# Software-pipelining the GLA chunk loop: next-chunk decay factors and one gate block moved into idle gaps on DVE, ACT and PE

A Trainium2 kernel in raw Bass, reviewed for correctness before it was run.

## The reference

~~~python
import jax, jax.numpy as jnp
from jax import lax
import numpy as np
D_MODEL = 1024
BATCH = 1
SEQ = 1024
DEPTH = 1
DEC_BATCH = 8
DEC_SEQ = 4
PAST_LEN = 8192
PAGE_SIZE = 128
D_CONV = D_MODEL // 2
CONV_WIDTH = 31
GLA_HEADS = 4
GLA_DK = D_MODEL // 8
GLA_DV = D_MODEL // 4
GLA_RANK = 16
GLA_GATE_NORM = 16.0
GLA_CHUNK = 16
QK_W = GLA_HEADS * GLA_DK
V_W = GLA_HEADS * GLA_DV
N_GROUPS = 4
EXPERTS_PER_GROUP = 8
N_EXPERTS = N_GROUPS * EXPERTS_PER_GROUP
TOP_K = 2
D_EXPERT = D_MODEL // 2
ROUTE_BLOCK = 128
EPS = 1e-6
IN_SPLITS = (2 * D_CONV, QK_W, QK_W, V_W, V_W, GLA_RANK, D_MODEL, D_MODEL)
IN_WIDTH = sum(IN_SPLITS)
kernel_name = "hybrid_conv_gla_hiermoe_step"
def rms_norm(x, g):
    xf = x.astype(jnp.float32)
    y = xf * lax.rsqrt(jnp.mean(xf * xf, axis=-1, keepdims=True) + EPS)
    return (y * g.astype(jnp.float32)).astype(x.dtype)
def conformer_conv(u_in, buf, conv_dw, conv_db, ln_g, ln_b, w_pw):
    a, b = jnp.split(u_in, 2, axis=-1)
    u = a * jax.nn.sigmoid(b)
    full = jnp.concatenate([buf.astype(u.dtype), u], axis=1)
    y = lax.conv_general_dilated(full, conv_dw[:, None, :].astype(u.dtype), window_strides=(1,),
                                 padding='VALID', dimension_numbers=('NWC', 'WIO', 'NWC'),
                                 feature_group_count=D_CONV) + conv_db
    yf = y.astype(jnp.float32)
    mu = jnp.mean(yf, axis=-1, keepdims=True)
    var = jnp.mean(jnp.square(yf - mu), axis=-1, keepdims=True)
    yn = ((yf - mu) * lax.rsqrt(var + EPS) * ln_g + ln_b).astype(u.dtype)
    out = jax.nn.silu(yn) @ w_pw
    return out, full[:, -(CONV_WIDTH - 1):]
def gla_recurrence(q, k, v, log_a, s0, chunk):
    B, L = q.shape[:2]
    n = L // chunk
    def to_chunks(t):
        return t.astype(jnp.float32).reshape(B, n, chunk, GLA_HEADS, t.shape[-1]).transpose(1, 0, 3, 2, 4)
    qc, kc, vc, gc = to_chunks(q), to_chunks(k), to_chunks(v), to_chunks(log_a)
    causal = jnp.tril(jnp.ones((chunk, chunk), dtype=bool))[:, :, None]
    def step(s, inp):
        q_, k_, v_, g_ = inp
        b = jnp.cumsum(g_, axis=2)
        o_inter = jnp.einsum('bhtk,bhkv->bhtv', q_ * jnp.exp(b), s)
        diff = b[:, :, :, None, :] - b[:, :, None, :, :]
        decay = jnp.exp(jnp.where(causal, diff, -jnp.inf))
        att = jnp.einsum('bhtk,bhsk,bhtsk->bhts', q_, k_, decay)
        o = o_inter + jnp.einsum('bhts,bhsv->bhtv', att, v_)
        b_last = b[:, :, -1:, :]
        s_new = jnp.exp(b_last[:, :, 0, :])[..., None] * s + jnp.einsum(
            'bhsk,bhsv->bhkv', k_ * jnp.exp(b_last - b), v_)
        return s_new, o
    s_fin, o = lax.scan(step, s0.astype(jnp.float32), (qc, kc, vc, gc))
    o = o.transpose(1, 0, 3, 2, 4).reshape(B, L, GLA_HEADS, GLA_DV)
    return o, s_fin
def hier_moe(x, w_rg, b_rg, w_re, b_re, w_g, w_u, w_d):
    shp = x.shape
    xt = x.reshape(-1, D_MODEL)
    T = xt.shape[0]
    xf = xt.astype(jnp.float32)
    p_group = jax.nn.softmax(xf @ w_rg.astype(jnp.float32) + b_rg.astype(jnp.float32), axis=-1)
    g_idx = jnp.argmax(p_group, axis=-1)
    p_sel = jnp.take_along_axis(p_group, g_idx[:, None], axis=1)
    e_logits = (xf @ w_re.astype(jnp.float32) + b_re.astype(jnp.float32)).reshape(T, N_GROUPS, EXPERTS_PER_GROUP)
    e_logits = jnp.take_along_axis(e_logits, g_idx[:, None, None], axis=1)[:, 0]
    top_v, top_i = lax.top_k(e_logits, TOP_K)
    w_pair = p_sel * jax.nn.softmax(top_v, axis=-1)
    eid = (g_idx[:, None] * EXPERTS_PER_GROUP + top_i).reshape(-1).astype(jnp.int32)
    tok = jnp.arange(T * TOP_K, dtype=jnp.int32) // TOP_K
    wt = w_pair.reshape(-1)
    order = jnp.argsort(eid)
    eid_s, tok_s, wt_s = eid[order], tok[order], wt[order]
    counts = jnp.bincount(eid, length=N_EXPERTS)
    padded = (counts + ROUTE_BLOCK - 1) // ROUTE_BLOCK * ROUTE_BLOCK
    raw_start = jnp.cumsum(counts) - counts
    pad_end = jnp.cumsum(padded)
    pad_start = pad_end - padded
    dest = pad_start[eid_s] + (jnp.arange(T * TOP_K, dtype=jnp.int32) - raw_start[eid_s])
    n_blocks = -(-(T * TOP_K) // ROUTE_BLOCK) + N_EXPERTS
    n_rows = n_blocks * ROUTE_BLOCK
    row_tok = jnp.zeros((n_rows,), jnp.int32).at[dest].set(tok_s)
    row_wt = jnp.zeros((n_rows,), jnp.float32).at[dest].set(wt_s)
    block_e = jnp.minimum(jnp.searchsorted(pad_end, jnp.arange(n_blocks) * ROUTE_BLOCK, side='right'),
                          N_EXPERTS - 1)
    xb = xt[row_tok].reshape(n_blocks, ROUTE_BLOCK, D_MODEL)
    def expert_block(args):
        xblk, e = args
        hidden = jax.nn.silu(xblk @ w_g[e]) * (xblk @ w_u[e])
        return hidden @ w_d[e]
    yb = lax.map(expert_block, (xb, block_e))
    y = jax.ops.segment_sum(yb.reshape(n_rows, D_MODEL).astype(jnp.float32) * row_wt[:, None],
                            row_tok, num_segments=T)
    return y.astype(x.dtype).reshape(shp)
def decoder_layer(x, conv_buf, gla_s, norm_mix, w_in, b_gates, w_gla_gate_up, b_gla_gate_up,
                  conv_dw, conv_db, conv_ln_g, conv_ln_b, w_conv_out, gla_norm_g, w_gla_out, w_out,
                  norm_ffn, w_router_group, b_router_group, w_router_expert, b_router_expert,
                  w_expert_gate, w_expert_up, w_expert_down):
    B, L, _ = x.shape
    hn = rms_norm(x, norm_mix)
    proj = hn @ w_in
    split_points = np.cumsum(np.array(IN_SPLITS))[:-1].tolist()
    u_glu, q, k, v, r, a_low, gate_c, gate_g = jnp.split(proj, split_points, axis=-1)
    conv_out, new_buf = conformer_conv(u_glu, conv_buf, conv_dw, conv_db, conv_ln_g, conv_ln_b, w_conv_out)
    log_a = jax.nn.log_sigmoid((a_low @ w_gla_gate_up + b_gla_gate_up).astype(jnp.float32)) / GLA_GATE_NORM
    chunk = GLA_CHUNK if L % GLA_CHUNK == 0 else L
    o, new_s = gla_recurrence(q.reshape(B, L, GLA_HEADS, GLA_DK) * (GLA_DK ** -0.5),
                              k.reshape(B, L, GLA_HEADS, GLA_DK),
                              v.reshape(B, L, GLA_HEADS, GLA_DV),
                              log_a.reshape(B, L, GLA_HEADS, GLA_DK), gla_s, chunk)
    o = rms_norm(o.astype(x.dtype), gla_norm_g.reshape(GLA_HEADS, GLA_DV)).reshape(B, L, V_W)
    gla_out = (o * jax.nn.silu(r)) @ w_gla_out
    gc = jax.nn.sigmoid(gate_c + b_gates[:D_MODEL])
    gg = jax.nn.sigmoid(gate_g + b_gates[D_MODEL:])
    h = x + (gc * conv_out + gg * gla_out) @ w_out
    h = h + hier_moe(rms_norm(h, norm_ffn), w_router_group, b_router_group, w_router_expert,
                     b_router_expert, w_expert_gate, w_expert_up, w_expert_down)
    return h, new_buf.astype(x.dtype), new_s.astype(x.dtype)
def setup_inputs(seed: int = 0) -> dict:
    key = jax.random.key(seed)
    ks = jax.random.split(key, 32)
    f32 = jnp.float32
    nrm = lambda k, shape, s: jax.random.normal(k, shape, f32) * s
    L_ = DEPTH
    return {
        "x_prompt": nrm(ks[0], (BATCH, SEQ, D_MODEL), 1.0),
        "x_sample": nrm(ks[1], (DEC_BATCH, DEC_SEQ, D_MODEL), 1.0),
        "state_conv": nrm(ks[2], (L_, DEC_BATCH, CONV_WIDTH - 1, D_CONV), 0.5),
        "state_gla": nrm(ks[3], (L_, DEC_BATCH, GLA_HEADS, GLA_DK, GLA_DV), 0.3),
        "norm_mix": 1.0 + nrm(ks[4], (L_, D_MODEL), 0.02),
        "w_in": nrm(ks[5], (L_, D_MODEL, IN_WIDTH), D_MODEL ** -0.5),
        "b_gates": nrm(ks[6], (L_, 2 * D_MODEL), 0.02),
        "w_gla_gate_up": nrm(ks[7], (L_, GLA_RANK, QK_W), GLA_RANK ** -0.5),
        "b_gla_gate_up": nrm(ks[8], (L_, QK_W), 0.1),
        "conv_dw": nrm(ks[9], (L_, CONV_WIDTH, D_CONV), CONV_WIDTH ** -0.5),
        "conv_db": nrm(ks[10], (L_, D_CONV), 0.02),
        "conv_ln_g": 1.0 + nrm(ks[11], (L_, D_CONV), 0.02),
        "conv_ln_b": nrm(ks[12], (L_, D_CONV), 0.02),
        "w_conv_out": nrm(ks[13], (L_, D_CONV, D_MODEL), D_CONV ** -0.5),
        "gla_norm_g": 1.0 + nrm(ks[14], (L_, V_W), 0.02),
        "w_gla_out": nrm(ks[15], (L_, V_W, D_MODEL), V_W ** -0.5),
        "w_out": nrm(ks[16], (L_, D_MODEL, D_MODEL), D_MODEL ** -0.5),
        "norm_ffn": 1.0 + nrm(ks[17], (L_, D_MODEL), 0.02),
        "w_router_group": nrm(ks[18], (L_, D_MODEL, N_GROUPS), D_MODEL ** -0.5),
        "b_router_group": nrm(ks[19], (L_, N_GROUPS), 0.01),
        "w_router_expert": nrm(ks[20], (L_, D_MODEL, N_EXPERTS), D_MODEL ** -0.5),
        "b_router_expert": nrm(ks[21], (L_, N_EXPERTS), 0.01),
        "w_expert_gate": nrm(ks[22], (L_, N_EXPERTS, D_MODEL, D_EXPERT), D_MODEL ** -0.5),
        "w_expert_up": nrm(ks[23], (L_, N_EXPERTS, D_MODEL, D_EXPERT), D_MODEL ** -0.5),
        "w_expert_down": nrm(ks[24], (L_, N_EXPERTS, D_EXPERT, D_MODEL), D_EXPERT ** -0.5),
        "norm_final": 1.0 + nrm(ks[25], (D_MODEL,), 0.02),
    }
def reference(x_prompt, x_sample, state_conv, state_gla, norm_mix, w_in, b_gates, w_gla_gate_up,
              b_gla_gate_up, conv_dw, conv_db, conv_ln_g, conv_ln_b, w_conv_out, gla_norm_g, w_gla_out,
              w_out, norm_ffn, w_router_group, b_router_group, w_router_expert, b_router_expert,
              w_expert_gate, w_expert_up, w_expert_down, norm_final):
    hp, hs = x_prompt, x_sample
    bp = x_prompt.shape[0]
    conv_p, gla_p, conv_s, gla_s = [], [], [], []
    for l in range(DEPTH):
        params = (norm_mix[l], w_in[l], b_gates[l], w_gla_gate_up[l], b_gla_gate_up[l], conv_dw[l],
                  conv_db[l], conv_ln_g[l], conv_ln_b[l], w_conv_out[l], gla_norm_g[l], w_gla_out[l],
                  w_out[l], norm_ffn[l], w_router_group[l], b_router_group[l], w_router_expert[l],
                  b_router_expert[l], w_expert_gate[l], w_expert_up[l], w_expert_down[l])
        buf0 = jnp.zeros((bp, CONV_WIDTH - 1, D_CONV), x_prompt.dtype)
        s0 = jnp.zeros((bp, GLA_HEADS, GLA_DK, GLA_DV), jnp.float32)
        hp, cb, sb = decoder_layer(hp, buf0, s0, *params)
        conv_p.append(cb)
        gla_p.append(sb)
        hs, cb, sb = decoder_layer(hs, state_conv[l], state_gla[l], *params)
        conv_s.append(cb)
        gla_s.append(sb)
    y_prompt = rms_norm(hp, norm_final)
    y_sample = rms_norm(hs, norm_final)
    new_conv_prompt = jnp.stack(conv_p, axis=0)
    new_gla_prompt = jnp.stack(gla_p, axis=0)
    new_conv_sample = jnp.stack(conv_s, axis=0)
    new_gla_sample = jnp.stack(gla_s, axis=0)
    return (y_prompt, y_sample, new_conv_prompt, new_gla_prompt, new_conv_sample, new_gla_sample)
_drawn_inputs = setup_inputs
def setup_inputs(seed=0):
    import zlib
    import numpy as np
    out = dict(_drawn_inputs(seed))
    spreads = {}
    factors = {'b_gates': 4.414,
     'conv_ln_b': 12.061,
     'gla_norm_g': 14.589,
     'b_router_group': 13.693,
     'b_router_expert': 15.347,
     'norm_final': 22.025,
     'conv_db': 3.282,
     'conv_ln_g': 12.45,
     'norm_ffn': 4.253}
    for name, (base, spread) in spreads.items():
        noise = np.random.default_rng([zlib.crc32(name.encode()), seed]).standard_normal(out[name].shape)
        drawn = base * np.exp(spread * noise) if base else spread * noise
        out[name] = __import__('jax').numpy.asarray(drawn.astype(out[name].dtype))
    for name, factor in factors.items():
        out[name] = (out[name] * factor).astype(out[name].dtype)
    return out
~~~

## The kernel before

This version passed the check below.

Parts that the change does not touch are left out, as marked.

~~~python
from contextlib import ExitStack
import concourse.bass as bass
from concourse import mybir
F32 = mybir.dt.float32
FR = mybir.dt.float32r
I32 = mybir.dt.int32
U32 = mybir.dt.uint32
I8 = mybir.dt.int8
ALU = mybir.AluOpType
ACT = mybir.ActivationFunctionType
AX_X = mybir.AxisListType.X
P = 128
BIG = 3.0e38
EPS = 1e-6
GATE_NORM = 16.0
NO_PAIR = 4096
def hybrid_layer(nc, a, o):
    SEQ, D = a["x_prompt"].shape[1:]
    NB, NS = a["x_sample"].shape[:2]
    CW = a["conv_dw"].shape[1]
    DC = a["conv_dw"].shape[2]
    _, _, H, DK, DV = a["state_gla"].shape
    RANK = a["w_gla_gate_up"].shape[1]
    NE, _, DE = a["w_expert_gate"].shape[1:]
    NG = a["w_router_group"].shape[2]
    EG = NE // NG
    QK, VW = H * DK, H * DV
    S_T = NB * NS
    T = SEQ + S_T
    KC = D // P
    CC = DC // P
    FC = DE // P
    NCH = SEQ // P
    NT = NCH + 1
    BLK = T // 3
    LV = 7
    CAP = NT * P
    MAXX = 2 * T // (P + 1)
    NBX = NCH
    PAD = CW - 1
    UP = PAD + SEQ
    US = PAD + NS
    UW = UP + NB * US
    assert D == 1024 and T % 3 == 0 and BLK <= 512 and DK == P and DV == 256 and DE == 512
    C_B, C_Q, C_K = DC, 2 * DC, 2 * DC + QK
    C_V = C_K + QK
    C_R = C_V + VW
    C_A = C_R + VW
    C_G = C_A + RANK
# ... lines 50 to 52 left out
    qkb_scr = nc.dram_tensor("qkb_scr", [3, H, P, T], F32).ap()
    vr_scr = nc.dram_tensor("vr_scr", [2, T, VW], F32).ap()
    gate_scr = nc.dram_tensor("gate_scr", [2 * KC, P, T], F32).ap()
    h_scr = nc.dram_tensor("h_scr", [T, D], F32).ap()
    xn_scr = nc.dram_tensor("xn_scr", [T, D], F32).ap()
    y_scr = nc.dram_tensor("y_scr", [2 * T, D], F32).ap()
    slot_scr = nc.dram_tensor("slot_scr", [NE * CAP, 2], I32).ap()
    more_scr = nc.dram_tensor("more_scr", [16, 4], I32).ap()
    ctx = ExitStack()
    with ctx:
        def sb(name, shape, dt=F32):
            return ctx.enter_context(nc.sbuf_tensor(name, shape, dt))
        def sem(name):
            return ctx.enter_context(nc.semaphore(name))
        SLOT = KC * 512
# ... lines 68 to 80 left out
        O_UO = 6 * R16
        O_Y = O_UO + 4 * KC * T
        O_VR = O_Y + 4 * CC * T
        O_GW = O_VR + R16
        O_QE = O_GW + R16
        KB2 = 4 * H * P
        O_STATE = O_QE + 4 * KB2
        O_EB = O_STATE + 2 * KB2
        O_ON = O_EB + KB2
        O_ST = O_ON + 2 * KB2
# ... lines 91 to 158 left out
        banks = [ctx.enter_context(nc.psum_tensor(f"bank{i}", [P, 512], F32)) for i in range(8)]
# ... lines 160 to 289 left out
        NPROJ = 1 + H + 4 * CC
        VRJ = 4 * NT
# ... lines 292 to 320 left out
        NF = NE * NBX
# ... lines 322 to 335 left out
        W_GATE, W_UP, W_DOWN = range(3)
        RAW = (0, 2, 1)
        RAWV = [wring[:, r, :] for r in RAW]
        HALF = SLOT // 2
        def maybe(eng, more, work, other=None):
            if more is None:
                work()
# ... lines 343 to 348 left out
        def settle(eng):
            eng.sem_inc(waits_carried, 1)
        def load_w(sp, kind, e):
            w = a[("w_expert_gate", "w_expert_up", "w_expert_down")[kind]]
# ... lines 353 to 371 left out
        def pick(dve, t, r, mp):
# ... lines 373 to 378 left out
            dve.max_index(gi8[0:r, :], gm8[0:r, :], gl[0:r, :])
            dve.tensor_scalar(ngm[0:r, :], gm8[0:r, 0:1], -1.0, None, ALU.mult).then_inc(gmax_made, 1)
            dve.drain()
            dve.tensor_copy(gif[0:r, :], gi8[0:r, 0:1])
# ... lines 383 to 421 left out
        def _(sp):
# ... lines 423 to 433 left out
            with sp.Fori(1, NCH // 2) as i:
                for b in range(2):
                    sp.wait_ge(xn_made, i * 2 + b + 1)
                    sp.dma_start(xt[b], xp_flat[bass.ds(i * 256 + b * P, P), :]).then_inc(x_loaded[b], 16)
            sp.wait_ge(xn_made, NCH + 1)
            sp.dma_start(xt[0][0:S_T, :], xs_flat).then_inc(x_loaded[0], 16)
# ... lines 440 to 454 left out
            for b in range(3):
                sp.wait_ge(vr_spilled[b], 16 * VRJ // 3)
            def load_chunk(b, t0, n):
                for w in range(3):
                    sp.dma_start(qkb[b][:, w, :, 0:n], qkb_scr[w, :, :, t0].rearrange("h p t -> p h t")) \
                      .then_inc(chunk_loaded[b], 16)
                for w in range(2):
                    sp.dma_start(vrbuf[0:n, b, w, :], vr_scr[w, t0, :]).then_inc(vrc_loaded[b], 16)
            sp.wait_ge(proj_ready, 1 + H)
            for b in range(2):
# ... lines 465 to 519 left out
            with sp.Fori(0, MAXX // 2) as i:
                for b in range(2):
                    def further_loads():
# ... lines 523 to 528 left out
                        settle(sp)
                        sp.dma_start(more_col[b], slot_scr[bass.ds(at_slot, P), :]).then_inc(more_idx[b], 16)
                        for kind in (W_GATE, W_UP, W_DOWN):
                            sp.wait_ge(wL_made[kind], j * 2 + 2 * NE)
# ... lines 533 to 550 left out
        def _(pool):
# ... lines 552 to 555 left out
            pool.memset(rowmask[:, :], 1.0).then_inc(const_step, 1)
            pool.memset(eps_t, EPS).then_inc(const_step, 1)
            pool.memset(attn[:, :, :], 0.0).then_inc(const_step, 1)
            pool.wait_ge(const_step, 7)
# ... lines 560 to 623 left out
            with pool.Fori(0, NCH) as c:
                for k in range(2):
                    pool.wait_ge(gate_taken, c * 6 + (3 * k + 5))
                    pool.dma_start(gate_scr[bass.ds(c * 2 + k, 1)].rearrange("a p t -> (a p) t"), st[k]) \
                        .then_inc(st_spilled[k], 16)
# ... lines 629 to 651 left out
            for t in range(NT + 2):
# ... lines 653 to 658 left out
                if t >= 2:
                    r = rows(t - 2)
                    pool.wait_ge(slot_made, t - 1)
                    for k in range(2):
                        pool.indirect_dma_start(
                            out=slot_scr, out_offset=bass.IndirectOffsetOnAxis(ap=sloti[0:r, t - 2, k:k + 1], axis=0),
                            in_=pay[0:r, t - 2, k, :], in_offset=None).then_inc(scattered, 16)
            it = {"channel_multiplier": 0, "allow_small_or_imprecise_dtypes": True}
            pool.iota(m_base, [[CAP, NE], [P, NBX]], base=P, **it)
# ... lines 668 to 732 left out
        def _(pe):
# ... lines 734 to 761 left out
            pe.wait_ge(a_loaded, 32)
            project(0, lambda k: wal[:, k, :], lambda k: nT[:, k, :], RANK, KC)
            pe.wait_ge(taken[0], 1)
            for h in range(H):
                project(1 + h, lambda k: wup[:, h * DK:(h + 1) * DK], lambda k: alow, P, 1)
            n = 1 + H
            for s in range(4):
                pe.wait_ge(w_loaded[s % 2], 16 * (s // 2 + 1))
                for j in range(CC):
                    last = project(n, lambda k: wslot[s % 2][:, k, j * P:(j + 1) * P], lambda k: nT[:, k, :], P, KC)
                    n += 1
                pe.drain().then_inc(w_free[s % 2], 1)
# ... lines 774 to 809 left out
            pe.wait_ge(conv_made, 1)
            pe.wait_ge(vr_staged, VRJ)
            for j in range(3):
                for c in range(CC):
                    last = mm(bk[2 * j][:, 0:BLK], mean_w[:, :], ybuf[:, c, j * BLK:(j + 1) * BLK], c == 0, c == CC - 1)
                last.then_inc(mean_ready, 1)
            for j in range(3):
                pe.wait_ge(squared, j + 1)
                for c in range(CC):
                    last = mm(bk[2 * j + 1][:, 0:BLK], mean_w[:, :], sq[j % 2][:, c, :], c == 0, c == CC - 1)
                last.then_inc(var_ready, 1)
            pe.wait_ge(normed, 3)
            def gate_block(c, b, k, j):
                g = k * 3 + j
                pe.wait_ge(gate_taken, c * 6 + (g + 1))
                for q in range(KC):
                    last = mm(bk[g % 2][:, 0:BLK], gw[b][:, q, k * P:(k + 1) * P],
                              nT[:, q, j * BLK:(j + 1) * BLK], q == 0, q == KC - 1)
                last.then_inc(gate_ready, 1)
            def chunk(c, b, i):
                pe.wait_ge(gw_loaded[b], i * 16 + 16)
                for j in range(3):
                    gate_block(c, b, 0, j)
                pe.wait_ge(prep_made, c + 1)
                lv = lev.rearrange("p l (h t) -> p l h t", h=H)
                for l in range(LV + 2):
                    x = (LV + 2) * b + l
                    pe.wait_ge(lev_taken, c * (LV + 2) + (l + 1))
                    dst = bk[2 + x % 2]
                    for h in range(H):
                        if l < LV:
                            m = 64 >> l
                            right = lv[:, l, h, :].rearrange("p (n z i) -> p n z i", z=2, i=m)[:, :, 1, :]
                            last = mm(dst[:, 64 * h:64 * h + 64].rearrange("p (n i) -> p n i", i=m),
                                      lv[:, l, h, :], right, True, True)
                        elif l == LV:
                            last = mm(dst[:, P * h:P * h + P], qkb[b][:, 1, h, :], qkb[b][:, 0, h, :], True, True)
                        else:
                            last = pe.transpose(dst[:, P * h:P * h + P], kdT[:, h, :], ident[:, :])
                    last.then_inc(lev_ready, 1)
                pe.wait_ge(lev_taken, c * (LV + 2) + (LV + 4))
                pe.wait_ge(s_made, c + 1)
                pe.wait_ge(vrc_loaded[b], i * 32 + 32)
                for h in range(H):
                    dst = bk[4 + h // 2][:, DV * (h % 2):DV * (h % 2 + 1)]
                    mm(dst, attn[:, h, :], vrbuf[:, b, 0, h * DV:(h + 1) * DV], True, False)
                    last = mm(dst, qe[:, h, :], state[:, h, :], False, True)
                last.then_inc(o_ready, 1)
                for h in range(H):
                    last = mm(bk[6 + h // 2][:, DV * (h % 2):DV * (h % 2 + 1)], kdn[:, h * P:(h + 1) * P],
                              vrbuf[:, b, 0, h * DV:(h + 1) * DV], True, True)
                last.then_inc(ds_ready, 1)
                for j in range(3):
                    gate_block(c, b, 1, j)
                pe.drain().then_inc(gw_free, 1)
                o_transposes(P, c + 1)
                pe.wait_ge(oT_taken, c + 1)
            def o_transposes(r, wait):
                pe.wait_ge(on_made, wait)
                for k in range(KC):
                    last = pe.transpose(bk[4 + k // 4][:, P * (k % 4):P * (k % 4) + r],
                                        onorm[0:r, k * P:(k + 1) * P], ident[0:r, 0:r])
                last.then_inc(oT_ready, 1)
            with pe.Fori(0, NCH // 2) as i:
                for b in range(2):
                    chunk(i * 2 + b, b, i)
            NL = NCH * (LV + 2)
            R = S_T
            pe.wait_ge(prep_made, NCH + 1)
            for x, l in enumerate((LV - 2, LV - 1, LV)):
# ... lines 880 to 882 left out
                for h in range(H):
                    if l < LV:
                        w = lev.rearrange("p l (h t) -> p l h t", h=H)[:, l, h, 0:R]
                        right = w.rearrange("p (n z i) -> p n z i", z=2, i=m)[:, :, 1, :]
                        last = mm(bk[2][0:R, 16 * h:16 * h + 16].rearrange("p (n i) -> p n i", i=m), w, right,
                                  True, True)
                    else:
                        last = mm(bk[2][0:R, R * h:R * h + R], qkb[0][:, 1, h, 0:R], qkb[0][:, 0, h, 0:R],
                                  True, True)
                last.then_inc(lev_ready, 1)
            pe.wait_ge(lev_taken, NL + 2 + 3)
            for h in range(H):
                last = pe.transpose(bk[2][0:R, P * h:P * h + P], kdT[:, h, 0:R], ident[:, :])
            last.then_inc(lev_ready, 1)
            pe.wait_ge(lev_taken, NL + 2 + 4)
            pe.wait_ge(gate_taken, 2 + 6 * NCH)
            pe.wait_ge(vrc_loaded[0], 32 * (NCH // 2 + 1))
            pe.wait_ge(s_made, 1 + NCH)
            for h in range(H):
                mm(bk[4 + h][0:R, 0:DV], attn[0:R, h, 0:R], vrbuf[0:R, 0, 0, h * DV:(h + 1) * DV], True, False,
                   skip_group_check=True)
            pe.wait_ge(qem_made, 1)
            qem = lev_qem()
            kdm = lev_kdm()
            for b in range(NB):
                pe.wait_ge(s0_loaded[b % 2], 16 * (b // 2 + 1))
                s0 = vrbuf[:, 1, b % 2, :].rearrange("p (h v) -> p h v", h=H)
                for h in range(H):
                    last = mm(bk[4 + h][0:R, 0:DV], qem[:, b, h, :], s0[:, h, :], False, b == NB - 1,
                              skip_group_check=True)
                if b == NB - 1:
                    last.then_inc(o_ready, 1)
                pe.wait_ge(kdm_made, b + 1)
                if b >= 1:
                    pe.wait_ge(snew_made, b)
                for h in range(H):
                    last = mm(bk[h // 2][:, DV * (h % 2):DV * (h % 2 + 1)], kdm[b % 2][0:R, h * P:(h + 1) * P],
                              vrbuf[0:R, 0, 0, h * DV:(h + 1) * DV], True, True)
                last.then_inc(sds_ready, 1)
            pe.wait_ge(on_made, NCH + 1)
            o_transposes(R, NCH + 1)
            pe.wait_ge(oT_taken, NCH + 1)
            pe.wait_ge(snew_made, NB)
            pe.wait_ge(y_ready, 3)
            pe.wait_ge(w_loaded[0], 16 * 5)
            for j in range(KC):
                if j:
                    pe.wait_ge(conv_taken, j)
                for q in range(3):
                    for k in range(CC):
                        last = mm(bk[q][:, 0:BLK], wide[0][:, k, j * P:(j + 1) * P],
                                  ybuf[:, k, q * BLK:(q + 1) * BLK], k == 0, k == CC - 1)
                last.then_inc(conv_ready, 1)
                if j:
# ... lines 937 to 989 left out
            pe.wait_ge(slot_made, NT)
            mm(bk[7][:, 0:NE], ones[:, 0:P], macc[:, :], True, True).then_inc(count_ready, 1)
            pe.wait_ge(lists_f, 1)
            lf = lst_f.rearrange("e (s w) -> e s w", w=2)
# ... lines 994 to 1001 left out
            def mm3(out, left, right, first, stop):
# ... lines 1003 to 1005 left out
                return mm(out, ll, rh, False, stop)
            def block_products(n, b, nxt, more):
                pe.wait_ge(xe_made, n + 1)
                for kind, bank, done in ((W_GATE, bk[2], eg_done), (W_UP, bk[3], eu_done)):
# ... lines 1010 to 1046 left out
        def _(act):
# ... lines 1048 to 1051 left out
            act.sem_inc(ey_taken, 1)
            def rms_tile(b, r, i2, loaded):
                act.wait_ge(x_loaded[b], loaded)
                act.wait_ge(nT_made, i2 + 1)
                f(xn[b][0:r, :], xt[b][0:r, :], ACT.Square, accum_out=ss[b][0:r, :])
                act.drain()
                f(rstd[b][0:r, :], ss[b][0:r, :], ACT.Sqrt, scale=1.0 / D, bias=eps_t[0:r, :]).then_inc(x_rms, 1)
            for t in range(NT):
                rms_tile(t % 2, rows(t), t, t // 2 * 16 + 16)
# ... lines 1061 to 1064 left out
            for h in range(H):
# ... lines 1066 to 1072 left out
                act.drain()
                f(absz[h % 2], absz[h % 2], ACT.Exp, scale=-1.0)
                act.drain()
                f(absz[h % 2], absz[h % 2], ACT.Ln, bias=1.0).then_inc(ln_made, 1)
            for n in range(1 + H, 1 + H + CC):
                c = n - 1 - H
# ... lines 1079 to 1082 left out
            for m in range(2 * H):
# ... lines 1084 to 1087 left out
                for j in range(3):
                    last = f(st[m % 2][:, j * BLK:(j + 1) * BLK], bk[3 * (n % 2) + j][:, 0:BLK], ACT.Copy,
                             scale=float(DK) ** -0.5 if m < H else 1.0)
                last.then_inc(taken[n % 2], 1)
                act.drain().then_inc(qk_staged, 1)
            for b in range(2):
                act.wait_ge(st_spilled[b], 16 * H)
            for m in range(VRJ):
                r = rows(m % NT)
                act.wait_ge(vr_ready, m + 1)
                if m >= 3:
                    act.wait_ge(vr_spilled[m % 3], 16 * (m // 3))
                f(st3[m % 3][0:r, :], bk[m % 6][0:r, :], ACT.Copy if m < VRJ // 2 else ACT.Silu) \
                    .then_inc(vr_staged, 1)
            for b in range(3):
# ... lines 1103 to 1110 left out
            for j in range(3):
                act.wait_ge(centred, j + 1)
                if j == 2:
                    act.wait_ge(var_ready, 1)
                f(sq[j % 2], ybuf[:, :, j * BLK:(j + 1) * BLK], ACT.Square).then_inc(squared, 1)
            for j in range(3):
                act.wait_ge(var_ready, j + 1)
                f(stdb[j], bk[2 * j + 1][:, 0:BLK], ACT.Sqrt, bias=eps_t).then_inc(std_ready, 1)
            for j in range(3):
                act.wait_ge(normed, j + 1)
                for c in range(CC):
                    v = ybuf[:, c, j * BLK:(j + 1) * BLK]
                    last = f(v, v, ACT.Silu, scale=par[:, 24 + c:25 + c], bias=par[:, 28 + c:29 + c])
                last.then_inc(y_ready, 1)
            act.wait_ge(newc_out, 3 * 16)
            def gate_out(c, k, j):
                g = k * 3 + j
                act.wait_ge(gate_ready, c * 6 + (g + 1))
                if j == 0:
                    act.wait_ge(st_spilled[k], c * 16 + 16 * H)
                settle(act)
                f(st[k][:, j * BLK:(j + 1) * BLK], bk[g % 2][:, 0:BLK], ACT.Identity,
                  bias=par[:, bass.ds(c * 2 + k, 1)]).then_inc(gate_taken, 1)
            INV = 1.0 / GATE_NORM
            with act.Fori(0, NCH // 2) as i:
                for b in range(2):
                    c = act.snap(i * 2 + b)
                    for l in range(LV):
                        act.wait_ge(diff_made, c * (LV + 1) + (l + 1))
                        f(lev[:, l, :], lev[:, l, :], ACT.Exp, scale=INV).then_inc(exp_made, 1)
                        if l in (2, 5):
                            gate_out(c, 0, l // 3)
                    act.wait_ge(diff_made, c * (LV + 1) + (LV + 1))
                    f(ebuf[:, :, :], qkb[b][:, 2, :, :], ACT.Exp, scale=INV).then_inc(exp_made, 1)
                    f(kdT[:, :, :], kdT[:, :, :], ACT.Exp, scale=INV).then_inc(exp_made, 1)
                    gate_out(c, 0, 2)
                    act.wait_ge(o_ready, c + 1)
                    for h in range(H):
                        f(lev[:, h, 0:DV], bk[4 + h // 2][:, DV * (h % 2):DV * (h % 2 + 1)], ACT.Square,
                          accum_out=ss4[:, h:h + 1])
                    act.drain()
                    f(rstd4, ss4, ACT.Sqrt, scale=1.0 / DV, bias=eps_t).then_inc(o_rms, 1)
                    for j in range(3):
                        gate_out(c, 1, j)
            R = S_T
            d0, e0 = NCH * (LV + 1), NCH * (LV + 2)
            for x, l in enumerate((LV - 2, LV - 1)):
                v = lev[:, l, :].rearrange("p (h t) -> p h t", h=H)[:, :, 0:R]
                act.wait_ge(diff_made, d0 + x + 1)
                f(v, v, ACT.Exp, scale=INV).then_inc(exp_made, 1)
            act.wait_ge(diff_made, d0 + 3)
            f(ebuf[:, :, 0:R], qkb[0][:, 2, :, 0:R], ACT.Exp, scale=INV).then_inc(exp_made, 1)
            f(kdT[:, :, 0:R], kdT[:, :, 0:R], ACT.Exp, scale=INV).then_inc(exp_made, 1)
            act.wait_ge(o_ready, NCH + 1)
            for h in range(H):
                f(flat(kdT)[0:R, 0:DV], bk[4 + h][0:R, 0:DV], ACT.Square, accum_out=ss4[0:R, h:h + 1])
                act.drain()
            f(rstd4[0:R, :], ss4[0:R, :], ACT.Sqrt, scale=1.0 / DV, bias=eps_t[0:R, :]).then_inc(o_rms, 1)
            for j in range(KC):
                act.wait_ge(gates_loaded[j % 2], 32 * (j // 2 + 1))
                f(st[j % 2], st[j % 2], ACT.Sigmoid)
                f(ggate[j % 2], ggate[j % 2], ACT.Sigmoid).then_inc(gates_sig, 1)
            for t in range(NT + 1):
                if t < NT:
                    b, r = t % 2, rows(t)
                    act.wait_ge(h_made, t + 1)
                    if t >= 2:
                        act.wait_ge(h_spilled[b], 32 * (t // 2))
                        act.wait_ge(hnT_made, t - 1)
                    f(hn[b][0:r, :], hh[b][0:r, :], ACT.Square, accum_out=ss[b][0:r, :])
                    act.drain()
                    f(rstd[b][0:r, :], ss[b][0:r, :], ACT.Sqrt, scale=1.0 / D, bias=eps_t[0:r, :]) \
                        .then_inc(h_squared, 1)
                if t >= 1:
                    r = rows(t - 1)
                    act.wait_ge(gmax_made, t)
                    f(gexp[0:r, :], gl[0:r, 0:NG], ACT.Exp, bias=ngm[0:r, :], accum_out=gsum[0:r, :]) \
                        .then_inc(gsum_made, 1)
                    act.wait_ge(dtop_made, t)
                    f(etop[0:r, :], dtop[0:r, :], ACT.Exp).then_inc(etop_made, 1)
            def weight_high(kind, n):
                act.wait_ge(mw_loaded[kind], n * 16 + 16)
                for hf in range(2):
                    cs = slice(hf * HALF, (hf + 1) * HALF)
                    f(wH[kind][:, cs], RAWV[kind][:, cs], ACT.Copy).then_inc(wH_made[kind], 1)
            def x_high(n, b):
# ... lines 1197 to 1199 left out
                last.then_inc(xeH_made, 1)
            def act_block(n, b, free, nxt, more):
                act.wait_ge(eg_done, n + 1)
                f(sgate, bk[2], ACT.Silu).then_inc(sg_made, 1)
                if nxt:
                    maybe(act, more, lambda: weight_high(W_GATE, n + 1))
                act.wait_ge(hidT_ready, n + 1)
                f(hidTH[:, :, :].rearrange("p k t -> p (k t)"), bk[4], ACT.Copy).then_inc(hidTH_made, 1)
                if nxt:
                    def work():
                        x_high(n + 1, 1 - b)
# ... lines 1211 to 1236 left out
            for t in range(NT):
# ... lines 1238 to 1240 left out
                act.drain()
                f(rstd4[0:r, b:b + 1], ss4[0:r, b:b + 1], ACT.Sqrt, scale=1.0 / D, bias=eps_t[0:r, :]).then_inc(f_rms, 1)
        @block.vector
        def _(dve):
# ... lines 1245 to 1254 left out
            def norm_tile(b, r, t):
# ... lines 1256 to 1258 left out
                dve.tensor_scalar(xn[b][0:r, :], xt[b][0:r, :], rstd[b][0:r, :], None, ALU.mult) \
                    .then_inc(xn_made, 1)
            def take_tile(b, r, t, t0):
                dve.wait_ge(xT_ready, t + 1)
                for q in range(2):
# ... lines 1264 to 1276 left out
            for h in range(H):
# ... lines 1278 to 1280 left out
                dve.wait_ge(absz_made, h + 1)
                bias = par[:, 16 + h:17 + h]
                for j in range(3):
                    dve.tensor_scalar(minz[:, j * BLK:(j + 1) * BLK], bk[3 * (n % 2) + j][:, 0:BLK], bias,
                                      0.0, ALU.add, ALU.min)
                dve.drain()
# ... lines 1287 to 1289 left out
                spans = [(c * P, P) for c in range(NCH)] + [(SEQ + b * NS, NS) for b in range(NB)]
                for t0, n_t in spans:
                    last = dve.tensor_tensor_scan(az[:, t0:t0 + n_t], ones[:, 0:n_t], minz[:, t0:t0 + n_t], 0.0,
                                                  ALU.mult, ALU.add)
                last.then_inc(b_made, 1)
# ... lines 1295 to 1314 left out
            for c in range(CC):
                tap, db = dwT[:, c:c + 1], par[:, 20 + c:21 + c]
                dve.tensor_scalar(ybuf[:, c, 0:SEQ], u[:, c, 0:SEQ], tap, db, ALU.mult, ALU.add)
                dve.tensor_scalar(ysamp[:, c], us[:, c, :, 0:NS], tap, db, ALU.mult, ALU.add)
            with dve.Fori(1, CW) as w:
                dve.drain()
                for c in range(CC):
                    tap = dwT[:, bass.ds(w * CC + c, 1)]
                    dve.scalar_tensor_tensor(ybuf[:, c, 0:SEQ], u[:, c, bass.ds(w, SEQ)], tap, ybuf[:, c, 0:SEQ],
                                             ALU.mult, ALU.add)
                    dve.scalar_tensor_tensor(ysamp[:, c], us[:, c, :, bass.ds(w, NS)], tap, ysamp[:, c],
                                             ALU.mult, ALU.add)
            dve.drain().then_inc(conv_made, 1)
# ... lines 1328 to 1330 left out
                mean = bk[2 * j][:, 0:BLK].unsqueeze(1).broadcast_to([P, CC, BLK])
                tt(v, v, mean, ALU.subtract).then_inc(centred, 1)
            for j in range(3):
                dve.wait_ge(std_ready, j + 1)
                dve.reciprocal(stdb[j], stdb[j])
                dve.drain()
                v = ybuf[:, :, j * BLK:(j + 1) * BLK]
                tt(v, v, stdb[j].unsqueeze(1).broadcast_to([P, CC, BLK]), ALU.mult).then_inc(normed, 1)
            dve.wait_ge(attn_zero, 1)
            dve.memset(state[:, :, :], 0.0)
            dve.drain().then_inc(s_made, 1)
            dve.sem_inc(lev_taken, 2)
            def halves(x, m, n_t=P):
                v = x.rearrange("p h (n z) -> p (h n) z", z=2 * m) if n_t == P else x
                return v[..., 0:m], v[..., m:2 * m], v[..., m - 1:m]
            def chunk(c, b, i, t0):
                dve.wait_ge(chunk_loaded[b], i * 48 + 48)
                q, k, B = (qkb[b][:, w, :, :] for w in range(3))
                for l in range(LV):
                    m = 64 >> l
                    le, ri = lev_halves(l, m)
                    bl, br_, bm = halves(B, m)
                    mid = bm.broadcast_to([P, H * P // (2 * m), m])
                    tt(ri, br_, mid, ALU.subtract)
                    tt(le, mid, bl, ALU.subtract).then_inc(diff_made, 1)
                tt(kdT[:, :, :], B[:, :, P - 1:P].broadcast_to([P, H, P]), B, ALU.subtract).then_inc(diff_made, 1)
                for l in range(LV):
                    m = 64 >> l
                    le, ri = lev_halves(l, m)
                    dve.wait_ge(exp_made, c * (LV + 2) + (l + 1))
                    tt(ri, ri, halves(q, m)[1], ALU.mult)
                    tt(le, le, halves(k, m)[0], ALU.mult)
                dve.wait_ge(exp_made, c * (LV + 2) + (LV + 2))
                tt(qe[:, :, :], q, ebuf[:, :, :], ALU.mult)
                tt(kdT[:, :, :], kdT[:, :, :], k, ALU.mult).then_inc(prep_made, 1)
                for l in range(LV + 2):
                    x = (LV + 2) * b + l
                    src = bk[2 + x % 2]
                    dve.wait_ge(lev_ready, c * (LV + 2) + (l + 1))
                    settle(dve)
                    take_level(l, src, P)
                dve.wait_ge(ds_ready, c + 1)
                for h in range(H):
                    last = dve.scalar_tensor_tensor(state[:, h, :], state[:, h, :], ebuf[:, h, P - 1:P],
                                                    bk[6 + h // 2][:, DV * (h % 2):DV * (h % 2 + 1)],
                                                    ALU.mult, ALU.add)
                last.then_inc(s_made, 1)
                dve.wait_ge(o_rms, c + 1)
                dve.wait_ge(vrc_loaded[b], i * 32 + 32)
                dve.reciprocal(rstd4, rstd4)
                dve.drain()
                for h in range(H):
                    last = dve.scalar_tensor_tensor(onorm[:, h * DV:(h + 1) * DV],
                                                    bk[4 + h // 2][:, DV * (h % 2):DV * (h % 2 + 1)],
                                                    rstd4[:, h:h + 1], vrbuf[:, b, 1, h * DV:(h + 1) * DV],
                                                    ALU.mult, ALU.mult)
                last.then_inc(on_made, 1)
                take_oT(c + 1, P, t0)
            def take_oT(ready, r, t0):
                dve.wait_ge(oT_ready, ready)
                for q in range(2):
                    last = tt(oT[:, 4 * q:4 * q + 4, t0],
                              bk[4 + q].rearrange("p (k t) -> p k t", t=P)[:, :, 0:r],
                              bc(par[:, 32 + 4 * q:36 + 4 * q], r), ALU.mult)
                last.then_inc(oT_taken, 1)
            def lev_halves(l, m):
                v = lev[:, l, :].rearrange("p (n z) -> p n z", z=2 * m)
                return v[:, :, 0:m], v[:, :, m:2 * m]
            def take_level(l, src, r):
                if l < LV:
# ... lines 1401 to 1404 left out
                            dst, masks[0:r, l * 64:l * 64 + r // 2].rearrange("p (n i) -> p n i", i=m),
                            src[0:r, h * (r // 2):(h + 1) * (r // 2)].rearrange("p (n i) -> p n i", i=m))
                    last.then_inc(lev_taken, 1)
                    dve.drain()
                elif l == LV:
                    for h in range(H):
                        last = dve.copy_predicated(attn[0:r, h, 0:r], masks[0:r, LV * 64:LV * 64 + r],
                                                   src[0:r, h * r:(h + 1) * r])
                    last.then_inc(lev_taken, 1)
                    dve.drain()
                else:
                    dve.tensor_copy(kdn[0:r, :], src[0:r, :]).then_inc(lev_taken, 1)
            with dve.Fori(0, NCH // 2) as i:
                for b in range(2):
                    chunk(dve.snap(i * 2 + b), b, i, bass.ds(i * 256 + b * P, P))
            R = S_T
            e0, l0 = NCH * (LV + 2), NCH * (LV + 2)
            dve.wait_ge(chunk_loaded[0], 48 * (NCH // 2 + 1))
            q, k, B = (qkb[0][:, w, :, 0:R] for w in range(3))
            def samp(x, m):
                v = x.rearrange("p h (n z) -> p h n z", z=2 * m)
                return v[:, :, :, 0:m], v[:, :, :, m:2 * m], v[:, :, :, m - 1:m]
            def samp_lev(l):
                return lev[:, l, :].rearrange("p (h t) -> p h t", h=H)[:, :, 0:R]
            for l in (LV - 2, LV - 1):
                m = 64 >> l
                for h in range(H):
# ... lines 1432 to 1435 left out
                    last = tt(le[:, 0], mid, bl[:, 0], ALU.subtract)
                last.then_inc(diff_made, 1)
            for h in range(H):
                bb = B[:, h, :].rearrange("p (n z) -> p n z", z=NS)
                last = tt(kdT[:, h, 0:R].rearrange("p (n z) -> p n z", z=NS),
                          bb[:, :, NS - 1:NS].broadcast_to([P, NB, NS]), bb, ALU.subtract)
            last.then_inc(diff_made, 1)
            for x, l in enumerate((LV - 2, LV - 1)):
                m = 64 >> l
                dve.wait_ge(exp_made, e0 + x + 1)
                for h in range(H):
                    le, ri, _ = samp(samp_lev(l)[:, h:h + 1], m)
# ... lines 1448 to 1450 left out
                    tt(le[:, 0], le[:, 0], kl[:, 0], ALU.mult)
            dve.wait_ge(exp_made, e0 + 4)
            tt(qe[:, :, 0:R], q, ebuf[:, :, 0:R], ALU.mult)
            tt(kdT[:, :, 0:R], kdT[:, :, 0:R], k, ALU.mult).then_inc(prep_made, 1)
            dve.memset(attn[0:R, :, 0:R], 0.0)
            dve.memset(flat(gwork)[:, 0:NB * H * R], 0.0)
# ... lines 1457 to 1466 left out
            for b in range(NB):
                if b >= 2:
                    dve.wait_ge(sds_ready, b - 1)
                dve.tensor_scalar(lev_kdm()[b % 2][0:R, :], kdn[0:R, :], rowmask[0:R, b:b + 1], None, ALU.mult) \
                    .then_inc(kdm_made, 1)
                if b >= 1:
                    new_state(dve, b - 1)
            new_state(dve, NB - 1)
            dve.wait_ge(o_rms, NCH + 1)
            dve.wait_ge(vrc_loaded[0], 32 * (NCH // 2 + 1))
            dve.reciprocal(rstd4[0:R, :], rstd4[0:R, :])
            dve.drain()
            for h in range(H):
                last = dve.scalar_tensor_tensor(onorm[0:R, h * DV:(h + 1) * DV], bk[4 + h][0:R, 0:DV],
                                                rstd4[0:R, h:h + 1], vrbuf[0:R, 0, 1, h * DV:(h + 1) * DV],
                                                ALU.mult, ALU.mult)
# ... lines 1483 to 1571 left out
            def x_low(n, b):
# ... lines 1573 to 1576 left out
                last.then_inc(xe_made, 1)
            def dve_block(n, b, nxt, more):
                if nxt:
                    maybe(dve, more, lambda: weight_low(W_GATE, n + 1, [0]))
# ... lines 1581 to 1630 left out
_INS = ["x_prompt", "x_sample", "state_conv", "state_gla", "norm_mix", "w_in", "b_gates", "w_gla_gate_up",
# ... lines 1632 to 1634 left out
_OUTS = {"y_prompt": (1, 1024, 1024), "y_sample": (8, 4, 1024), "new_conv_prompt": (1, 1, 30, 512),
         "new_gla_prompt": (1, 1, 4, 128, 256), "new_conv_sample": (1, 8, 30, 512),
         "new_gla_sample": (1, 8, 4, 128, 256)}
def kernel(**inputs):
# ... lines 1639 to 1643 left out
    for name in _INS:
        x = np.ascontiguousarray(inputs[name])
        arrays[f"in_{name}"] = x
        a[name] = nc.dram_tensor(f"in_{name}", x.shape, mybir.dt.from_np(x.dtype), kind="ExternalInput").ap()
    for name, shape in _OUTS.items():
        o[name] = nc.dram_tensor(f"out_{name}", shape, F32, kind="ExternalOutput").ap()
# ... lines 1650 to 1653 left out
~~~

## The change

The change overlaps neighbouring chunks of the GLA recurrence. DVE and ACT build the decay factors of chunk c+1 (`prepare`, `factors`) right after chunk c's output is normalised, before its transposed output is copied out. The first block of the second gate is cut into eight matmuls that PE issues between the level products. The wait for the copied-out transposes moves from the end of a chunk to just before the next write of banks 4 and 5, with `oT_taken` primed by one. The last two chunks are peeled out of the ACT and DVE loops.

~~~diff
--- before.py
+++ after.py
@@ -818,15 +818,17 @@
                 for c in range(CC):
                     last = mm(bk[2 * j + 1][:, 0:BLK], mean_w[:, :], sq[j % 2][:, c, :], c == 0, c == CC - 1)
                 last.then_inc(var_ready, 1)
             pe.wait_ge(normed, 3)
-            def gate_block(c, b, k, j):
+            def gate_block(c, b, k, j, parts=range(KC)):
                 g = k * 3 + j
-                pe.wait_ge(gate_taken, c * 6 + (g + 1))
-                for q in range(KC):
+                if parts[0] == 0:
+                    pe.wait_ge(gate_taken, c * 6 + (g + 1))
+                for q in parts:
                     last = mm(bk[g % 2][:, 0:BLK], gw[b][:, q, k * P:(k + 1) * P],
                               nT[:, q, j * BLK:(j + 1) * BLK], q == 0, q == KC - 1)
-                last.then_inc(gate_ready, 1)
+                if parts[-1] == KC - 1:
+                    last.then_inc(gate_ready, 1)
             def chunk(c, b, i):
                 pe.wait_ge(gw_loaded[b], i * 16 + 16)
                 for j in range(3):
                     gate_block(c, b, 0, j)
@@ -846,8 +848,11 @@
                             last = mm(dst[:, P * h:P * h + P], qkb[b][:, 1, h, :], qkb[b][:, 0, h, :], True, True)
                         else:
                             last = pe.transpose(dst[:, P * h:P * h + P], kdT[:, h, :], ident[:, :])
                     last.then_inc(lev_ready, 1)
+                    if l < KC:
+                        gate_block(c, b, 1, 0, [l])
+                pe.wait_ge(oT_taken, c + 1)
                 pe.wait_ge(lev_taken, c * (LV + 2) + (LV + 4))
                 pe.wait_ge(s_made, c + 1)
                 pe.wait_ge(vrc_loaded[b], i * 32 + 32)
                 for h in range(H):
@@ -858,13 +863,12 @@
                 for h in range(H):
                     last = mm(bk[6 + h // 2][:, DV * (h % 2):DV * (h % 2 + 1)], kdn[:, h * P:(h + 1) * P],
                               vrbuf[:, b, 0, h * DV:(h + 1) * DV], True, True)
                 last.then_inc(ds_ready, 1)
-                for j in range(3):
+                for j in range(1, 3):
                     gate_block(c, b, 1, j)
                 pe.drain().then_inc(gw_free, 1)
                 o_transposes(P, c + 1)
-                pe.wait_ge(oT_taken, c + 1)
             def o_transposes(r, wait):
                 pe.wait_ge(on_made, wait)
                 for k in range(KC):
                     last = pe.transpose(bk[4 + k // 4][:, P * (k % 4):P * (k % 4) + r],
@@ -897,8 +901,9 @@
             pe.wait_ge(lev_taken, NL + 2 + 4)
             pe.wait_ge(gate_taken, 2 + 6 * NCH)
             pe.wait_ge(vrc_loaded[0], 32 * (NCH // 2 + 1))
             pe.wait_ge(s_made, 1 + NCH)
+            pe.wait_ge(oT_taken, 1 + NCH)
             for h in range(H):
                 mm(bk[4 + h][0:R, 0:DV], attn[0:R, h, 0:R], vrbuf[0:R, 0, 0, h * DV:(h + 1) * DV], True, False,
                    skip_group_check=True)
             pe.wait_ge(qem_made, 1)
@@ -920,9 +925,9 @@
                               vrbuf[0:R, 0, 0, h * DV:(h + 1) * DV], True, True)
                 last.then_inc(sds_ready, 1)
             pe.wait_ge(on_made, NCH + 1)
             o_transposes(R, NCH + 1)
-            pe.wait_ge(oT_taken, NCH + 1)
+            pe.wait_ge(oT_taken, NCH + 2)
             pe.wait_ge(snew_made, NB)
             pe.wait_ge(y_ready, 3)
             pe.wait_ge(w_loaded[0], 16 * 5)
             for j in range(KC):
@@ -1131,28 +1136,38 @@
                 settle(act)
                 f(st[k][:, j * BLK:(j + 1) * BLK], bk[g % 2][:, 0:BLK], ACT.Identity,
                   bias=par[:, bass.ds(c * 2 + k, 1)]).then_inc(gate_taken, 1)
             INV = 1.0 / GATE_NORM
-            with act.Fori(0, NCH // 2) as i:
+            def factors(c, b, gate):
+                for l in range(LV):
+                    act.wait_ge(diff_made, c * (LV + 1) + (l + 1))
+                    f(lev[:, l, :], lev[:, l, :], ACT.Exp, scale=INV).then_inc(exp_made, 1)
+                    if l in (2, 5):
+                        gate(l // 3)
+                act.wait_ge(diff_made, c * (LV + 1) + (LV + 1))
+                f(ebuf[:, :, :], qkb[b][:, 2, :, :], ACT.Exp, scale=INV).then_inc(exp_made, 1)
+                f(kdT[:, :, :], kdT[:, :, :], ACT.Exp, scale=INV).then_inc(exp_made, 1)
+            def act_chunk(c, b, nxt):
+                for j in range(3):
+                    gate_out(c, 0, j)
+                act.wait_ge(o_ready, c + 1)
+                for h in range(H):
+                    f(lev[:, h, 0:DV], bk[4 + h // 2][:, DV * (h % 2):DV * (h % 2 + 1)], ACT.Square,
+                      accum_out=ss4[:, h:h + 1])
+                act.drain()
+                f(rstd4, ss4, ACT.Sqrt, scale=1.0 / DV, bias=eps_t).then_inc(o_rms, 1)
+                gate_out(c, 1, 0)
+                if nxt:
+                    factors(c + 1, 1 - b, lambda j: gate_out(c, 1, 1 + j))
+                else:
+                    for j in range(1, 3):
+                        gate_out(c, 1, j)
+            factors(0, 0, lambda j: None)
+            with act.Fori(0, NCH // 2 - 1) as i:
                 for b in range(2):
-                    c = act.snap(i * 2 + b)
-                    for l in range(LV):
-                        act.wait_ge(diff_made, c * (LV + 1) + (l + 1))
-                        f(lev[:, l, :], lev[:, l, :], ACT.Exp, scale=INV).then_inc(exp_made, 1)
-                        if l in (2, 5):
-                            gate_out(c, 0, l // 3)
-                    act.wait_ge(diff_made, c * (LV + 1) + (LV + 1))
-                    f(ebuf[:, :, :], qkb[b][:, 2, :, :], ACT.Exp, scale=INV).then_inc(exp_made, 1)
-                    f(kdT[:, :, :], kdT[:, :, :], ACT.Exp, scale=INV).then_inc(exp_made, 1)
-                    gate_out(c, 0, 2)
-                    act.wait_ge(o_ready, c + 1)
-                    for h in range(H):
-                        f(lev[:, h, 0:DV], bk[4 + h // 2][:, DV * (h % 2):DV * (h % 2 + 1)], ACT.Square,
-                          accum_out=ss4[:, h:h + 1])
-                    act.drain()
-                    f(rstd4, ss4, ACT.Sqrt, scale=1.0 / DV, bias=eps_t).then_inc(o_rms, 1)
-                    for j in range(3):
-                        gate_out(c, 1, j)
+                    act_chunk(act.snap(i * 2 + b), b, True)
+            for b in range(2):
+                act_chunk(NCH - 2 + b, b, b == 0)
             R = S_T
             d0, e0 = NCH * (LV + 1), NCH * (LV + 2)
             for x, l in enumerate((LV - 2, LV - 1)):
                 v = lev[:, l, :].rearrange("p (h t) -> p h t", h=H)[:, :, 0:R]
@@ -1339,13 +1354,14 @@
             dve.wait_ge(attn_zero, 1)
             dve.memset(state[:, :, :], 0.0)
             dve.drain().then_inc(s_made, 1)
             dve.sem_inc(lev_taken, 2)
+            dve.sem_inc(oT_taken, 1)
             def halves(x, m, n_t=P):
                 v = x.rearrange("p h (n z) -> p (h n) z", z=2 * m) if n_t == P else x
                 return v[..., 0:m], v[..., m:2 * m], v[..., m - 1:m]
-            def chunk(c, b, i, t0):
-                dve.wait_ge(chunk_loaded[b], i * 48 + 48)
+            def prepare(c, b, loaded):
+                dve.wait_ge(chunk_loaded[b], loaded)
                 q, k, B = (qkb[b][:, w, :, :] for w in range(3))
                 for l in range(LV):
                     m = 64 >> l
                     le, ri = lev_halves(l, m)
@@ -1362,8 +1378,9 @@
                     tt(le, le, halves(k, m)[0], ALU.mult)
                 dve.wait_ge(exp_made, c * (LV + 2) + (LV + 2))
                 tt(qe[:, :, :], q, ebuf[:, :, :], ALU.mult)
                 tt(kdT[:, :, :], kdT[:, :, :], k, ALU.mult).then_inc(prep_made, 1)
+            def chunk(c, b, i, t0, nxt):
                 for l in range(LV + 2):
                     x = (LV + 2) * b + l
                     src = bk[2 + x % 2]
                     dve.wait_ge(lev_ready, c * (LV + 2) + (l + 1))
@@ -1384,8 +1401,10 @@
                                                     bk[4 + h // 2][:, DV * (h % 2):DV * (h % 2 + 1)],
                                                     rstd4[:, h:h + 1], vrbuf[:, b, 1, h * DV:(h + 1) * DV],
                                                     ALU.mult, ALU.mult)
                 last.then_inc(on_made, 1)
+                if nxt is not None:
+                    prepare(c + 1, 1 - b, nxt)
                 take_oT(c + 1, P, t0)
             def take_oT(ready, r, t0):
                 dve.wait_ge(oT_ready, ready)
                 for q in range(2):
@@ -1413,11 +1432,15 @@
                     last.then_inc(lev_taken, 1)
                     dve.drain()
                 else:
                     dve.tensor_copy(kdn[0:r, :], src[0:r, :]).then_inc(lev_taken, 1)
-            with dve.Fori(0, NCH // 2) as i:
+            prepare(0, 0, 48)
+            with dve.Fori(0, NCH // 2 - 1) as i:
                 for b in range(2):
-                    chunk(dve.snap(i * 2 + b), b, i, bass.ds(i * 256 + b * P, P))
+                    chunk(dve.snap(i * 2 + b), b, i, bass.ds(i * 256 + b * P, P), i * 48 + 48 * (b + 1))
+            for b in range(2):
+                c = NCH - 2 + b
+                chunk(c, b, NCH // 2 - 1, slice(c * P, (c + 1) * P), 48 * NCH // 2 if b == 0 else None)
             R = S_T
             e0, l0 = NCH * (LV + 2), NCH * (LV + 2)
             dve.wait_ge(chunk_loaded[0], 48 * (NCH // 2 + 1))
             q, k, B = (qkb[0][:, w, :, 0:R] for w in range(3))
~~~

## The check

The check is the build for the chip, then a run in the instruction-level simulator with its race detector on. The run must end, and the outputs must be finite and agree with the reference within bounds. The ways it can end:

A. it passes
B. a data race: two accesses to the same memory (SBUF, PSUM or DRAM) that nothing orders, a PSUM bank conflict among them
C. a semaphore race: a wait that different increments can meet, or an increment or clear that is not ordered with a wait and can change what the wait sees
D. deadlock or hang: instructions wait on each other for ever, whether the build finds the cycle, the simulator stops, or the run times out
E. NaN or inf turns up in an output or on the way
F. wrong values: finite, but they differ from the reference by more than the check allows
G. a read of memory that was never written or still holds another tile's data, or an access out of bounds
H. the build refuses the kernel: no space, an operand or instruction that the hardware rules do not allow, or a check of the builder such as low-precision accumulation
I. the chip stops the program with an error

## The review, before the run

Sizes: NCH = 8, LV = 7, KC = 8. Each chunk has nine levels and six gate blocks.

**Banks 4/5 (o, then transposes).**
- PE writes o after `pe.wait_ge(oT_taken, c + 1)`. With `dve.sem_inc(oT_taken, 1)`, chunk 0 passes on the primer, and chunk c needs chunks 0..c-1 copied out.
- The transposes still wait `on_made`, which follows `o_rms`, so ACT's squares have finished reading.
- The sample part writes banks 4..7 after `oT_taken` 1+NCH = 9 and `s_made` 9. The final count is 1+8+1 = 10, and the wait is NCH+2 = 10.

**Banks 0/1 (gates).**
- Block g waits until block g-2 is taken (6c+g+1, with two primed).
- The split block g=3 waits once, at l=0, for g=1. ACT takes that in `act_chunk` before it waits for `o_ready`.
- Parts l=0..7 give q=0..7: start on q=0, and stop plus `gate_ready` on q=7. The ninth level adds no part.
- The group in bank 1 stays open while the levels start groups in banks 2/3. The Trainium skill's PSUM page says a first matmul clears the bits only of its own bank and quadrants, so the partial sum survives.

**Banks 2/3 and 6/7.** The `lev_taken` arithmetic is unchanged. `s_made` still guards the ds banks.

**lev.**
- ACT's squares use `lev[:, h, 0:DV]` as scratch. `prepare(c+1)` writes lev only after DVE waited `o_rms` c+1, which the Sqrt posts after `act.drain()`.
- PE's reads of lev are finished by `ds_ready` c+1.

**kdT, qe, ebuf, onorm.**
- PE's kdT transposes are covered by `lev_ready`, and its qe reads by `ds_ready`.
- ACT overwrites ebuf after the eighth `diff_made` of c+1. DVE posts that after its state update and a drain.
- onorm is rewritten only after `take_oT` waited for `oT_ready`.

**Counts.**
- `prepare`: 8 `diff_made` and 1 `prep_made`. `factors`: 9 `exp_made`. Both run eight times, so the sample offsets `d0` = 64 and `e0` = 72 hold.
- `chunk_loaded`: for b=0 the next chunk uses buffer 1 at 48i+48. For b=1 it uses buffer 0 at 48i+96. The peeled chunk 6 waits 48*8//2 = 192, the fourth load of buffer 1.
- ACT and DVE each run c = 0..5 in the loop and 6, 7 outside. The last chunk passes no next chunk and takes g=4, 5 directly.

**Deadlock.**
- PE on g=5 needs ACT's g=3, which ACT takes straight after `o_rms`.
- ACT's `factors(c+1)` stops for g=4 and g=5. PE issues both before its `on_made` wait.
- DVE's `prepare(c+1)` needs those exps but nothing from `oT_ready(c)`.
- PE's g=0, 1 of c+1 need g=4, 5 of c, taken inside `factors(c+1)`. No cycle is left.
- The chunk c+1 load can be held only by the release of chunk c-1, which is earlier. Pool's spill waits keep their order.

**Numerics.** The gate sums keep their order over q. No formula changes.

**Least trust.**
- The primer shifts every `oT_taken` threshold by one. The visible PE waits are adjusted, but SP's reload loop is not shown. If it waited on `oT_taken` rather than `on_made`, it would refill `vrbuf[b]` one chunk early. `on_made` marks the last read of `vrbuf` and is the natural guard, so this is unlikely.
- The sample code passes `skip_group_check=True` for interleaved groups, while the split gate block does not. A check that follows banks has no complaint. A check allowing one open group at a time would refuse it.
- `bass.ds(c * 2 + k, 1)` now also gets plain integers in the peeled chunks, which should resolve to a static slice.

Chances: A 77%, B 8%, C 2%, D 3%, E 1%, F 2%, G 1%, H 5%, I 1%.

Forecast: A.

## The result

The version passed the check.

## Which parts matter

Each of these was run through the same check:

- the change without its part at lines 822 to 850 (from `def gate_block(c, b, k, j):`) of the kernel before: deadlocked ("DeadlockException: Deadlock detected! / simulate(): machine quiescent with 37 timeline(s) still parked — deadlock: /   core 0 I-2337: parked on DeviceAcquire { device: Engine { engine: PE, component: WAIT_STAGE }, role: OTHER, parts: DeviceParts { mask: 65535, mode: 0 } }")
- the change without its part at lines 901 to 924 (from `for h in range(H):`) of the kernel before: failed with a data race ("PsumBankConflict: PSUM bank conflict (core 0): PE WRITE(bank4) and the earlier DVE READ(bank4) both use PSUM bank 4, partitions 0-31, and nothing orders them: the earlier instruction is DVE instruction #1107 and engine PE is only synchronized with DVE instructions through #1106. Two engines may not access one 2048-byte PSUM bank within the same 32-partition quadrant at the same time, reads included and whether or not their bytes overlap (here partitions 0-127 on DVE and 0-127 on PE): the bank is one single-ported RAM per partition and the hardware does n")
- the change without its part at lines 1135 to 1343 (from `with act.Fori(0, NCH // 2) as i:`) of the kernel before: deadlocked ("DeadlockException: Deadlock detected! / simulate(): machine quiescent with 17 timeline(s) still parked — deadlock: /   core 0 I-2173: parked on SemWait { wait: SyncWait { sync_type: semaphore, id: 174, ant_name: Some("oT_taken"), wait_mode: sem_ge_reg, wait_value: None, wait_reg: Some("PE_tmp_2092") }, receive_overhead_ns: 12 }")

## Why

**The lag of one chunk on banks 4 and 5.** In each chunk PE's order is `pe.wait_ge(oT_taken, c + 1)`, then the o matmuls, then `o_transposes`, which posts `oT_ready`. On DVE, `take_oT` waits for `oT_ready` and only then posts `oT_taken`. At c = 0 the wait for 1 therefore stands before the transposes that would lead to DVE's first regular increment. Only `dve.sem_inc(oT_taken, 1)` lets PE through.

The run without lines 1135 to 1343 also takes that line out, and it deadlocks with a PE register-valued wait parked on `oT_taken`. The only in-loop PE wait on that semaphore in the printed code is this one. The run restores the old ACT loop too, but the missing primer is enough to explain the stop.

**The shifted total.** The primer, eight chunks and the sample part make 1 + 8 + 1 = 10, so the last wait became `pe.wait_ge(oT_taken, NCH + 2)`. At the old value 9 it would pass before the sample `take_oT`.

The run without lines 901 to 924 gave a bank 4 conflict between a DVE read and a PE write, each on partitions 0-127.
- The sample o matmuls write only `[0:R]`, 32 partitions.
- The sample transposes stand behind `on_made`.
- A later PE write, past the weakened wait and in lines not printed, is the best fit. This is an inference.

That run also removes the added `pe.wait_ge(oT_taken, 1 + NCH)`. By code order `prep_made` NCH + 1 already follows chunk 7's `take_oT` on DVE, so the run does not show that this line is needed.

**The split gate block.** Levels l = 0..7 carry q = 0..7. The wait is taken once, and `gate_ready` is posted only where `parts[-1] == KC - 1`, so each chunk still posts six.

The run without lines 822 to 850 loses block 3 (and the in-loop `oT_taken` wait added beside it), and the counts for block 3 give the stop:
- Chunk 0 then posts five and chunk 1's first three blocks bring `gate_ready` to 8.
- ACT has taken six for chunk 0 and two for chunk 1, so with two primed `gate_taken` is 10.
- On ACT, `gate_out(1, 0, 2)` comes before its `o_ready` wait and needs `gate_ready` 9.
- On PE, chunk 1's block 4 comes after the o and ds matmuls and needs `gate_taken` 11.
- PE holds the ninth `gate_ready` behind its wait, and ACT holds the eleventh `gate_taken` behind its own.

The message names the PE wait stage, which fits. A slip that posted `gate_ready` once per part could have let ACT read a later block's bank before its sum was finished (not run).

**Early preparation.** `prepare(c + 1)` overwrites `lev`, `kdT` and `qe`.
- It follows `dve.wait_ge(o_rms, c + 1)`, which ACT posts after its squares into `lev` and a drain.
- It also follows `ds_ready` c + 1, which PE posts after reading `qe`.
- ACT overwrites `ebuf` only after the eighth `diff_made` of c + 1. DVE posts that after the state update that reads `ebuf`.

The passing run with its race detector agrees.

**Peeling.** ACT and DVE each run chunks 0 to 5 in the loop and 6 and 7 outside, so `d0` and `e0` hold. The peeled chunk 6 waits for 48 * 8 // 2 = 192, the fourth load of buffer 1.

**Not settled.** No run removes the in-loop `oT_taken` wait alone: the run without lines 822 to 850 takes it out and keeps the primer, but it also loses block 3 and deadlocks. By code order, `lev_taken` for chunk c comes after `take_oT` of chunk c-1 on DVE, so that wait may be redundant. SP's reload loop is not printed; only the pass speaks for it. No timing is shown.

## On a chip

The pass leaves open whether bank 1's partial sum survives on silicon while levels start groups in banks 2 and 3. The Trainium skill's PSUM page supports it, since a first matmul clears the written bits only in its own bank and quadrants. Nothing shown times the version, so the hoped-for overlap is also open.

## The review in hindsight

The forecast was right. What decided it was counting each moved semaphore to its end: "chunk 0 passes on the primer", and "The final count is 1+8+1 = 10, and the wait is NCH+2 = 10." Two of the runs with a part left out break at these places, one by deadlock on `oT_taken` and one by a bank 4 conflict. The third breaks where the review counted the split block's parts and its single `gate_ready`.

The concern over `skip_group_check` came to nothing: the check accepted a group left open in bank 1 while other banks started theirs.

There are two small flaws. "The chunk c+1 load can be held only by the release of chunk c-1" was stated without a line, because SP's loop is not printed; it should have been marked as assumed. The review also treated the moved PE waits as the guard of banks 4 and 5 without asking whether something else already ordered them. DVE's program order from `take_oT` to the next chunk's `lev_taken`, and to `prep_made` before the sample part, may already do so.

## What to carry to other kernels

When a wait moves from the end of a trip to the start of the next, check that something lets the first trip through, and if that is a primer, as here, raise every later threshold on that semaphore by the primer. Runs without these pieces ended in a deadlock and in a PSUM bank conflict. When a counted block of work is split into parts, check that the parts cover all of it and that the whole still posts exactly one increment, because the run that lost block 3 with its increment deadlocked, by the counts a chunk later.
